# A change to a kernel

A Trainium2 kernel in raw Bass. Each change is traced through the code before it is run; then its result is given, and at the end why.

## The inputs

From the reference program:

~~~python
D_MODEL = 1024
BATCH = 1
SEQ = 256
DEPTH = 1
HEAD_DIM = 64
H_SB = 6
H_MOBA = 5
H_DSA = 5
W_SB = H_SB * HEAD_DIM
W_MOBA = H_MOBA * HEAD_DIM
W_DSA = H_DSA * HEAD_DIM
MOBA_BLOCK = 256
MOBA_TOPK = 3
MOBA_Q_CHUNK = 64
DSA_TOPK_MAX = 256
IDX_HEADS = 8
IDX_DIM = 64
Q_BLOCK = 128
D_FF = -(-8 * D_MODEL // (3 * 256)) * 256
N_BRANCH = 3
D_IN = 3 * W_SB + 3 * W_MOBA + 3 * W_DSA + IDX_HEADS * IDX_DIM + IDX_DIM + IDX_HEADS + N_BRANCH * D_MODEL
RMS_EPS = 1e-6
NEG_BIG = -1e30
ALIBI_HEADS = H_MOBA + H_DSA
kernel_name = "hybrid_sb_moba_dsa_adaln_sandwich"
_drawn_inputs = setup_inputs
def setup_inputs(seed: int = 0) -> dict:
    key = jax.random.key(seed)
    ks = jax.random.split(key, 16)
    nrm = lambda k, shape, s: jax.random.normal(k, shape, jnp.float32) * s
    L, D = DEPTH, D_MODEL
    return {
        "x": nrm(ks[0], (BATCH, SEQ, D), 1.0),
        "c": nrm(ks[1], (BATCH, D), 1.0),
        "w_ada": nrm(ks[2], (L, D, 6 * D), 0.5 * D ** -0.5),
        "b_ada": nrm(ks[3], (L, 6 * D), 0.01),
        "g_pre_mix": 1.0 + nrm(ks[4], (L, D), 0.02),
        "g_post_mix": 1.0 + nrm(ks[5], (L, D), 0.02),
        "w_in": nrm(ks[6], (L, D, D_IN), D ** -0.5),
        "b_gate": nrm(ks[7], (L, N_BRANCH * D), 0.01),
        "w_proj_sb": nrm(ks[8], (L, W_SB, D), W_SB ** -0.5),
        "w_proj_moba": nrm(ks[9], (L, W_MOBA, D), W_MOBA ** -0.5),
        "w_proj_dsa": nrm(ks[10], (L, W_DSA, D), W_DSA ** -0.5),
        "w_o": nrm(ks[11], (L, D, D), D ** -0.5),
        "g_pre_ffn": 1.0 + nrm(ks[12], (L, D), 0.02),
        "g_post_ffn": 1.0 + nrm(ks[13], (L, D), 0.02),
        "w_up": nrm(ks[14], (L, D, 2 * D_FF), D ** -0.5),
        "w_down": nrm(ks[15], (L, D_FF, D), D_FF ** -0.5),
    }
def setup_inputs(seed=0):
    import zlib
    import numpy as np
    out = dict(_drawn_inputs(seed))
    spreads = {}
    factors = {'b_ada': 2.875,
     'g_pre_mix': 2.873,
     'g_post_mix': 8.0,
     'b_gate': 21.505,
     'g_pre_ffn': 22.579,
     'g_post_ffn': 33.176}
    for name, (base, spread) in spreads.items():
        noise = np.random.default_rng([zlib.crc32(name.encode()), seed]).standard_normal(out[name].shape)
        drawn = base * np.exp(spread * noise) if base else spread * noise
        out[name] = __import__('jax').numpy.asarray(drawn.astype(out[name].dtype))
    for name, factor in factors.items():
        out[name] = (out[name] * factor).astype(out[name].dtype)
    return out
~~~

## The kernel

This version passes the check below. Parts that the changes do not touch are left out, as marked.

~~~python
from contextlib import ExitStack
import concourse.bass as bass
from concourse import mybir
F32 = mybir.dt.float32
F32R = mybir.dt.float32r
ALU = mybir.AluOpType
ACT = mybir.ActivationFunctionType
AX_X = mybir.AxisListType.X
P = 128
D = 1024
KC = D // P
S = 256
TT = S // P
HD = 64
H_SB, H_MB, H_DS, H_IX = 6, 5, 5, 8
W_SB, W_MB, W_DS, W_IX = H_SB * HD, H_MB * HD, H_DS * HD, H_IX * HD
# ... lines 17 to 19 left out
SCALE = HD ** -0.5
MASKED = -1e30
TAKEN = -3e38
LOWEST = -3.4e38
SLOPES = [2.0 ** (-8.0 * (i + 1) / (H_MB + H_DS)) for i in range(H_MB + H_DS)]
CAUSAL = 3 * P
BANK = 512
sizes = [W_SB] * 3 + [W_MB] * 3 + [W_DS] * 3 + [W_IX, HD, H_IX, 3 * D]
offs = [sum(sizes[:i]) for i in range(len(sizes))]
(O_QSB, O_KSB, O_VSB, O_QMB, O_KMB, O_VMB, O_QDS, O_KDS, O_VDS, O_QIX, O_KIX, O_WIX, O_GATE) = offs
T_QIX, T_KIX, T_QMB, T_KMB, T_QSB, T_KSB, T_QDS, T_KDS = 0, 4, 5, 8, 11, 14, 17, 20
V_MB, V_SB, V_DS = 0, W_MB, W_MB + W_SB
GATE_BLOCKS = 3 * D // BANK
MIX_BLOCKS = [(O_KIX, HD + H_IX), (O_QIX, W_IX), (O_QMB, W_MB - HD), (O_KMB - HD, HD + W_MB), (O_VMB, W_MB),
              (O_QSB, W_SB), (O_KSB, W_SB), (O_VSB, W_SB), (O_QDS, W_DS - HD), (O_KDS - HD, HD + W_DS), (O_VDS, W_DS)]
MIX_BLOCKS += [(O_GATE + BANK * i, BANK) for i in range(GATE_BLOCKS)]
KEY_BLOCKS = (3, 9)
N_MIX = len(MIX_BLOCKS)
PROJ_COLS = 256
N_PROJ = D // PROJ_COLS
B_PROJ = N_MIX
B_WO = B_PROJ + N_PROJ
B_FFN = B_WO + 2
FSTEP = 2 * P
# ... lines 44 to 50 stand in the diff
        for n, c in enumerate(range(0, cols, P)):
            units.append((b, "features", base + c, min(P, cols - c), tile + n))
    def tokens(b, what, base, cols, dest):
        for t in range(TT):
            units.append((b, what, base, cols, (t, dest)))
    def keys(b, tq, tk, cols):
        features(b, tk, cols - HD)
        units.append((b, "last head", cols - HD, P, (tk + cols // P, tq + cols // P)))
# ... lines 59 to 66 stand in the diff
    tokens(7, "values", 0, W_SB, V_SB)
    features(8, T_QDS, W_DS - HD)
    keys(9, T_QDS, T_KDS, W_DS)
    tokens(10, "values", 0, W_DS, V_DS)
    for g in range(3 * D // P):
        units.append((11 + g // 4, "gate", g % 4 * P, P, g))
    return units
UNITS = mix_units()
# ... lines 75 to 97 left out
OUTPUT_AT = {}
# ... lines 99 to 148 left out
VEC_GATE, VEC_ADA, VEC_PRE_MIX, VEC_POST_MIX, VEC_PRE_FFN, VEC_POST_FFN, VEC_END = (
    0, 3 * KC, 9 * KC, 10 * KC, 11 * KC, 12 * KC, 13 * KC)
SIGMOID_FROM = max(EXP_AT) + 1
# ... lines 152 to 165 left out
def decoder_layer(nc, x, c, w_ada, b_ada, g_pre_mix, g_post_mix, w_in, b_gate, w_proj_sb,
                  w_proj_moba, w_proj_dsa, w_o, g_pre_ffn, g_post_ffn, w_up, w_down, out):
    ctx = ExitStack()
    with ctx:
        def sb(name, shape, dt=F32, scope=ctx):
            return scope.enter_context(nc.sbuf_tensor(name, shape, dt))
        def sem(name):
            return ctx.enter_context(nc.semaphore(name))
        raw = [sb(f"raw{i}", [P, KC * BANK]) for i in range(2)]
        whi = [sb(f"whi{i}", [P, KC * BANK], F32R) for i in range(2)]
        wlo = [sb(f"wlo{i}", [P, KC * BANK], F32R) for i in range(2)]
        xt = sb("xt", [P, TT, D])
        hcut = sb("hcut", [P, KC, 2, S], F32R)
        hhi, hlo = hcut[:, :, 0, :], hcut[:, :, 1, :]
# ... lines 180 to 184 left out
        h32 = xn[:, :, :].rearrange("p t (k n) -> p (t k) n", n=S)
# ... lines 186 to 189 left out
        pick = sb("pick", [P, 2])
        crep = sb("crep", [P, KC, 32])
        col = [sb(f"col{g}", [P, 16]) for g in range(3)]
        ssq = sb("ssq", [P, 8, 2])
        var, root_, rinv = (sb(name, [P, 8]) for name in ("var", "root", "rinv"))
# ... lines 195 to 200 left out
        qk = sb("qk", [P, 3 * KC, S], scope=mix)
# ... lines 202 to 205 left out
        mrow = sb("mrow", [P, BANK], scope=mix)
# ... lines 207 to 215 left out
        vecs = sb("vecs", [P, VEC_END], scope=mix)
# ... lines 217 to 221 left out
        htmp, rootrow = [b[:, 0:S] for b in bufp], buft[0][:, 0:S]
# ... lines 223 to 226 left out
        sb("early_pad", [P, (TT + 3 * KC // 4 + N_OCH // 4) * D + (N_OCH % 4 + FULL_OCH) * S], scope=early)
        wo_early = sb("wo_early", [P, 2, D], F32R, scope=early)
        wo_last = sb("wo_last", [P, 2, D], F32R, scope=early)
        early.close()
        gated_part = ExitStack()
        sb("prod_pad", [P, TT * D + (3 * KC + N_OCH + FULL_OCH) * S + 2 * D + BANK + 4 * CAUSAL + 3 * P + 2 * TT * 8 + VEC_END],
           scope=gated_part)
# ... lines 234 to 240 stand in the diff
        gb = [None] + [sb(f"gb{g}", [P, D], scope=ffn) for g in (1, 2)]
        draw = [sb(f"draw{i}", [P, 2, D], scope=ffn) for i in range(2)]
        dhi = [sb(f"dhi{i}", [P, 2, D], F32R, scope=ffn) for i in range(2)]
        dlo = [sb(f"dlo{i}", [P, 2, D], F32R, scope=ffn) for i in range(2)]
        fsil = [sb(f"fsil{i}", [P, 2, S], scope=ffn) for i in range(2)]
        usum = sb("usum", [P, 2, S], scope=ffn)
        fhi = [sb(f"fhi{i}", [P, 2, S], F32R, scope=ffn) for i in range(2)]
        flo = [sb(f"flo{i}", [P, 2, S], F32R, scope=ffn) for i in range(2)]
        ffn.close()
        psum = ctx.enter_context(nc.psum_tensor("psum", [P, 8, BANK], F32))
        bank = [psum[:, i, :] for i in range(8)]
        B_UNIT, B_Z, B_T, B_O, B_ADA = 0, 2, 4, 6, 7
# ... lines 253 to 266 stand in the diff
        down_in = [sem(f"down_in{i}") for i in range(2)]
        x_in, c_in, stored = [sem(f"x_in{t}") for t in range(TT)], sem("c_in"), sem("stored")
        consts, qscale_set = sem("consts"), sem("qscale_set")
        w_hi, w_lo = sem("w_hi"), sem("w_lo")
        units = sem("units")
        unit_read = sem("unit_read")
        gemv = sem("gemv")
# ... lines 274 to 276 left out
        c_ready = sem("c_ready")
        act_step, dve_step = sem("act_step"), sem("dve_step")
        ss_ready, var_ready, sqrt_ready, xn_ready = sem("ss_ready"), sem("var_ready"), sem("sqrt_ready"), sem("xn_ready")
# ... lines 280 to 286 left out
        vec_in, vec_turned, vec_ready = sem("vec_in"), sem("vec_turned"), sem("vec_ready")
# ... lines 288 to 291 left out
        ln_ready, sp_ready, sp_masked, sums, a_ready, a_masked = (sem("ln_ready"), sem("sp_ready"), sem("sp_masked"),
                                                                 sem("sums"), sem("a_ready"), sem("a_masked"))
# ... lines 294 to 304 left out
        ada_dram = w_ada.rearrange("l (p k) n -> p (l k) n", k=KC)
        in_dram = w_in.rearrange("l (k p) n -> p (l k) n", p=P)
# ... lines 307 to 311 left out
        def turned_two(i):
            return bank[(6, 7, 0, 1)[i]][:, :].rearrange("p (k n) -> p k n", n=S)
        def chunk_view(bufs, ends, k):
            if k >= 6 and ends is not None:
                return ends[k - 6][:, :]
            if k >= 6:
                k -= 3
# ... lines 319 to 326 stand in the diff
                return buf[:, 0:KC * n].rearrange("p (k n) -> p k n", n=n)
            if b < B_WO:
                return buf[:, 0:N_OCH * PROJ_COLS].rearrange("p (k n) -> p k n", n=PROJ_COLS)
            if b < B_FFN:
                return buf[:, :].rearrange("p (k n) -> p k n", n=D)
            return buf[:, :].rearrange("p (k n) -> p k n", n=BANK)
        def block_parts(b):
            every = slice(None)
# ... lines 335 to 352 left out
        def wo_raw(k):
            return block_view(raw[(B_WO + k // 4) % 2], B_WO)[:, k % 4, :]
# ... lines 355 to 357 left out
            return BLOCK_DONE[b - 2] if b >= 2 else 0
        @block.sync
        def _(sp):
# ... lines 361 to 383 stand in the diff
                dst, arrived = raw[b % 2], raw_in[b % 2]
                if b < FIRST_BLOCK + 2:
                    sp.wait_ge(w_hi, (6, 2 * KC)[b - FIRST_BLOCK])
                    sp.wait_ge(w_lo, (6, 2 * KC)[b - FIRST_BLOCK])
                else:
                    sp.wait_ge(w_hi, 4 * (b - 1))
                    sp.wait_ge(w_lo, 4 * (b - 1))
                if b < N_MIX:
                    c0, n = MIX_BLOCKS[b]
                    if b in KEY_BLOCKS:
                        view = block_view(dst, b)
                        sp.dma_start(view[:, :, 0:n - HD], in_dram[:, :, c0 + HD:c0 + n]).then_inc(arrived, 16)
                        sp.dma_start(view[:, :, n - HD:n], in_dram[:, :, c0:c0 + HD]).then_inc(arrived, 16)
                    else:
                        sp.dma_start(block_view(dst, b), in_dram[:, :, c0:c0 + n]).then_inc(arrived, 16)
                elif b < B_WO:
                    c0 = PROJ_COLS * (b - B_PROJ)
                    view = block_view(dst, b)
                    cols = slice(c0, c0 + PROJ_COLS)
                    for w, k0, n, last in ((w_proj_sb, 0, 3, None), (w_proj_moba, 3, 2, 7), (w_proj_dsa, 5, 2, 8)):
                        sp.dma_start(view[:, k0:k0 + n, :],
                                     w[0, 0:n * P, cols].rearrange("(k p) n -> p k n", p=P)).then_inc(arrived, 16)
                        if last is not None:
                            for p0 in (0, HD):
                                sp.dma_start(view[p0:p0 + HD, last, :], w[0, n * P:n * P + HD, cols]).then_inc(arrived, 16)
                    if b < B_PROJ + 2:
                        load_wo(4 * (b - B_PROJ) + 3)
                else:
# ... lines 412 to 419 stand in the diff
            def load_up(i, part):
                view = block_view(raw[part], B_FFN).rearrange("p k (a n) -> p k a n", a=2)
                for a in range(2):
                    sp.dma_start(view[:, :, a, :], up_dram[:, :, bass.ds(i * FSTEP + FF * a, FSTEP)]).then_inc(raw_in[part], 16)
            def load_down(i, slot):
                sp.dma_start(draw[slot][:, :, :], down_dram[:, bass.ds(2 * i, 2), :]).then_inc(down_in[slot], 16)
            for i in range(2):
                sp.wait_ge(wo_hi_done, max(WO_RANK[4 * i + kk] for kk in range(4)))
                sp.wait_ge(wo_lo_done, max(WO_RANK[4 * i + kk] for kk in range(4)))
                load_up(i, 1 - i)
                if i == 0:
                    sp.wait_ge(units, BLOCK_DONE[B_WO - 1])
                    sp.wait_ge(merged, KC)
                load_down(i, 1 - i)
            def load_step(i, part):
                sp.wait_ge(up_hi, 4 * (i - 2))
                sp.wait_ge(up_lo, 4 * (i - 2))
                load_up(i, part)
                sp.wait_ge(d_hi, i - 1)
                sp.wait_ge(d_lo, i - 1)
                load_down(i, 1 - part)
            sp.wait_ge(up_hi, 4)
# ... lines 442 to 450 left out
            for t in range(TT):
                for n in range(2):
                    cols = slice(BANK * n, BANK * (n + 1))
                    sp.wait_ge(x_new, 4 + 2 * t + n + 1)
                    sp.dma_start(out_dram[:, t, cols], xt[:, t, cols]).then_inc(stored, 16)
            sp.wait_ge(stored, 16 * 2 * TT)
        @block.gpsimd
        def _(pool):
            pool.memset(ident[:, :], 0.0).then_inc(consts, 1)
            pool.wait_ge(consts, 1)
            pool.affine_select(out=ident[:, :], in_=ident[:, :], compare_op=ALU.not_equal, fill=1.0,
                               base=0, pattern=[[-1, P]], channel_multiplier=1).then_inc(ident_ready, 1)
            pool.memset(tri[:, :], -1.0).then_inc(consts, 1)
            pool.memset(neg1[:, :], -1.0).then_inc(consts, 1)
            pool.iota(bufa[0][:, 0:P].bitcast(mybir.dt.int32), pattern=[[1, P]], base=0, channel_multiplier=-1).then_inc(consts, 1)
            pool.iota(bufa[0][:, P:CAUSAL].bitcast(mybir.dt.int32), pattern=[[1, 2 * P]], base=-P, channel_multiplier=-1).then_inc(consts, 1)
            pool.wait_ge(consts, 5)
            pool.affine_select(out=tri[:, :], in_=tri[:, :], compare_op=ALU.is_ge, fill=0.0,
                               base=0, pattern=[[-1, P]], channel_multiplier=1).then_inc(consts, 1)
            pool.tensor_copy(dist[:, :], bufa[0][:, :].bitcast(mybir.dt.int32)).then_inc(consts, 1)
            pool.wait_ge(consts, 7)
            for c0 in (0, 2 * P):
                pool.affine_select(out=dist[:, c0:c0 + P], in_=dist[:, c0:c0 + P], compare_op=ALU.is_ge, fill=MASKED,
                                   base=0, pattern=[[-1, P]], channel_multiplier=1).then_inc(consts, 1)
            def load_part(n):
# ... lines 476 to 481 stand in the diff
                pool.dma_start(ada_part[n % 2], ada_dram[:, k, c0:c0 + D]).then_inc(part_in[n % 2], 16)
            def store_gain(g):
                pool.wait_ge(grow_ready, g)
                pool.dma_start(gain_dram[g, :].rearrange("(k p) -> k p", p=P), grow[g][:, :]).then_inc(gain_out[g], 16)
            def load_gain(g):
                pool.wait_ge(gain_out[g], 16)
                pool.dma_start(gb[g][:, :], gain_dram[g:g + 1, :].to_broadcast([P, D])).then_inc(gain_in[g], 16)
            load_part(0)
            load_part(1)
            for u in range(FIRST_UNIT, N_UNITS):
                if u == max(LOGIT_PAIR_AT):
                    pool.wait_ge(score_added, TT * H_IX)
                    for c0 in (0, 2 * P):
                        pool.affine_select(out=score[:, c0:c0 + P], in_=score[:, c0:c0 + P], compare_op=ALU.is_ge, fill=MASKED,
                                           base=0, pattern=[[-1, P]], channel_multiplier=1).then_inc(score_masked, 1)
                if u in SECOND_AT and SECOND_AT[u] in SB_NO:
# ... lines 498 to 500 left out
                    for c0 in (0, 2 * P):
                        pool.affine_select(out=buft[n % 2][:, c0:c0 + P], in_=buft[n % 2][:, c0:c0 + P], compare_op=ALU.is_gt, fill=0.0,
                                           base=0, pattern=[[1, P]], channel_multiplier=-1).then_inc(a_masked, 1)
# ... lines 504 to 527 left out
        def _(act):
            steps = [0]
            def then(ins):
                steps[0] += 1
                ins.then_inc(act_step, 1)
                act.wait_ge(act_step, steps[0])
# ... lines 534 to 561 left out
            def modulate(t):
                act.wait_ge(x_turned, 2 * t + 1)
                act.wait_ge(col_ready, 3)
                for c in range(4):
                    act.activation(hx[:, t, c, :], bank[B_TURNED[t]][:, P * c:P * (c + 1)], ACT.Identity,
                                   bias=col[1][:, 8 + c:9 + c], scale=col[2][:, c:c + 1]).then_inc(h_act, 1)
            def cut_h(t):
                tokens = slice(P * t, P * (t + 1))
                for half, ready in enumerate((h_act, h_dve)):
                    act.wait_ge(ready, 4 * (t + 1))
                    act.activation(hhi[:, 4 * half:4 * half + 4, tokens], hx[:, t, 4 * half:4 * half + 4, :],
                                   ACT.Copy).then_inc(h_hi, 1)
            def keep_gain(g):
                act.wait_ge(gain_turned, g)
                act.activation(grow[g][:, :], bank[B_ADA][0:KC, 0:P], ACT.Copy).then_inc(grow_ready, 1)
            def take_unit(u):
                b, what, c0, n, dest = UNITS[u]
                src = first_place(u) if u < FIRST_UNIT else bank[B_UNIT + u % 2]
                act.wait_ge(units, 2 * (u // 2) + 2 if u < FIRST_UNIT else u + 1)
                if what == "index keys and weights":
                    act.activation(qk[0:HD, dest, :], src[0:HD, 0:S], ACT.Copy)
                    act.activation(qk[HD:2 * HD, dest, :], src[0:HD, 0:S], ACT.Copy)
                    ins = act.activation(wixt[HD:n, :], src[HD:n, 0:S], ACT.Copy)
                elif what == "features":
                    scale = SCALE if T_QSB <= dest < T_KSB else 1.0
                    if T_QMB <= dest < T_KMB:
                        scale = qscale[0:n, dest - T_QMB:dest - T_QMB + 1]
# ... lines 589 to 597 stand in the diff
                else:
                    if u == FIRST_GATE:
                        act.wait_ge(vec_ready, 1)
                    ins = act.activation(gates[:, dest, :], src[:, 0:S], ACT.Sigmoid if u >= SIGMOID_FROM else ACT.Identity,
                                         bias=vecs[:, VEC_GATE + dest:VEC_GATE + dest + 1])
                ins.then_inc(unit_read, 1)
            for w, k0 in ((b_ada, VEC_ADA), (g_pre_mix, VEC_PRE_MIX), (b_gate, VEC_GATE),
# ... lines 605 to 608 left out
            act.wait_ge(c_in, 16)
            act.activation(csil[:, :], ccol[:, :], ACT.Silu).then_inc(c_ready, 1)
            act.wait_ge(c_ready, 1)
# ... lines 612 to 635 stand in the diff
                if k == KC - 1:
                    act.preload_act_table_set("natural_log_exp_and_others")
            for q in range(4):
                cut_hi(FIRST_BLOCK, q)
            for u in range(FIRST_UNIT):
                take_unit(u)
            for u in range(FIRST_UNIT, N_UNITS):
                for b, q in PIECES_AT.get(u, []):
# ... lines 644 to 801 left out
        def _(dve):
            steps = [0]
            def then(ins):
                steps[0] += 1
                ins.then_inc(dve_step, 1)
                dve.wait_ge(dve_step, steps[0])
# ... lines 808 to 857 left out
            def accumulate(n):
                g, k, a = ADA_PARTS[n]
                sums, part = acc[:, D * a:D * (a + 1)], ada_part[n % 2]
# ... lines 861 to 865 left out
                if k == 0:
                    ins = dve.tensor_scalar(sums, part, csil[:, 0:1], None, ALU.mult)
                else:
                    ins = dve.scalar_tensor_tensor(sums, part, csil[:, k:k + 1], sums, ALU.mult, ALU.add)
                ins.then_inc(acc_done, 1)
            def rows(g):
                dve.wait_ge(summed, g)
                dve.tensor_copy(mrow[:, :], bank[B_ADA][:, :]).then_inc(m_ready, 1)
            for i, (h, ds) in enumerate((h, ds) for ds in (0, 1) for h in (0, 2, 4)):
                for odd in range(2 if h < 4 else 1):
                    ins = dve.memset(qscale[HD * odd:HD * (odd + 1), i:i + 1], SCALE / SLOPES[2 * (h + odd) + ds])
            ins.then_inc(qscale_set, 1)
            dve.wait_ge(c_ready, 1)
            dve.tensor_copy(crep[:, :, :], csil[:, :, None].to_broadcast([P, KC, 32])).then_inc(c_ready, 1)
            dve.wait_ge(ident_ready, 1)
            dve.tensor_reduce(pick[:, :], ident[:, :].rearrange("p (b a r) -> p a b r", a=2, r=32)[:, :, :, 0], AX_X, ALU.add).then_inc(pick_ready, 1)
# ... lines 882 to 897 stand in the diff
            then(dve.tensor_tensor(t2, v2, r2, ALU.mult))
# ... lines 899 to 946 stand in the diff
            def reach(n):
                return dsel if HEADS[n][0] == "ds" else dist
            for u in range(FIRST_UNIT, N_UNITS):
                for b, q in PIECES_AT.get(u, []):
                    cut_lo(b, q)
                for k in WO_AT.get(u, []):
                    cut_wo_lo(k)
                if u == FIRST_UNIT:
                    dve.wait_ge(wix_turned, 1)
                    then(dve.tensor_copy(wix[:, :, :], bank[B_ADA][:, 0:TT * H_IX].rearrange("p (t h) -> p t h", t=TT)))
                    dve.sem_inc(wix_ready, 1)
                if u in LOGIT_PAIR_AT:
                    for h in (2 * LOGIT_PAIR_AT[u], 2 * LOGIT_PAIR_AT[u] + 1):
                        dve.wait_ge(relu_ready, h + 1)
                        if h:
                            dve.wait_ge(score_added, TT * h)
                        for t, (c0, c1) in enumerate(((0, P), (P, CAUSAL))):
                            w = wix[:, t, h:h + 1]
                            if h == 0:
                                ins = dve.tensor_scalar(score[:, c0:c1], bufp[0][:, c0:c1], w, 0.0, ALU.mult, ALU.add)
                            else:
                                ins = dve.scalar_tensor_tensor(score[:, c0:c1], bufp[h % 2][:, c0:c1], w, score[:, c0:c1],
# ... lines 969 to 1167 left out
            dve.tensor_tensor(wlo[1][:, 0:D], gsum, whi[1][:, 0:D].bitcast(F32), ALU.subtract).then_inc(gate_lo, 1)
# ... lines 1169 to 1171 left out
            for n in range(2):
                cols = slice(BANK * n, BANK * (n + 1))
                then(dve.tensor_tensor(gb[2][:, cols], gb[2][:, cols], bank[B_UP[0][n]][:, :], ALU.mult))
            for t in range(TT):
                add_residual(1, t)
        @block.tensor
        def _(pe):
            def three(dst, a, b, first, last):
# ... lines 1180 to 1210 stand in the diff
            def turn_raw_x(i):
                for t in range(TT):
                    if i == 0:
                        pe.wait_ge(x_in[t], 16)
                    for c in (2 * i, 2 * i + 1):
                        mm = pe.transpose(turned(c)[:, P * t:P * (t + 1)], xt[:, t, P * c:P * (c + 1)], ident[:, :])
# ... lines 1217 to 1223 stand in the diff
                    w, h = products[i]
                    mm = pe.matmul(first_place(u)[0:n, :], w, h[:, k, :], start=k == 0 and i == 0 and u in (1, 2, 4, 6, 8),
                                   stop=k == KC - 1 and i == 2, skip_group_check=True)
                return mm
# ... lines 1228 to 1242 left out
            def turn_gain(g):
                pe.wait_ge(col_ready, g + 1)
                pe.transpose(bank[B_ADA][0:KC, 0:P], col[g][:, GAIN_COLUMNS[g]], ident[:, :]).then_inc(gain_turned, 1)
# ... lines 1246 to 1316 left out
            def output(heads):
# ... lines 1318 to 1322 left out
                if heads[0]:
                    pe.wait_ge(o_lo, heads[0])
                for keys in range(2):
                    for n in heads:
                        h, v0 = HEADS[n][1], HEADS[n][4]
                        p0, a = HD * (h % 2), buft[n % 2]
                        dst, cols = bank[B_O][p0:p0 + HD, :], slice(v0 + HD * h, v0 + HD * (h + 1))
                        if keys == 0:
                            pe.matmul(dst[:, 0:S], v[:, 0, cols], a[:, 0:S], start=True, stop=False, skip_group_check=True)
                        else:
                            pe.matmul(dst[:, P:S], v[:, 1, cols], a[:, S:CAUSAL], start=False, stop=True,
                                      skip_group_check=True).then_inc(o_ready, 1)
            pe.wait_ge(ident_ready, 1)
            for i in range(4):
# ... lines 1337 to 1373 stand in the diff
                pe.wait_ge(chunk_lo, k + 1)
                for u in range(FIRST_UNIT):
                    mm = first_unit(u, k)
                    if k == KC - 1:
# ... lines 1378 to 1387 stand in the diff
                    pe.wait_ge(col_ready, 1)
                    for t in range(TT):
                        mm = pe.transpose(bank[B_ADA][:, H_IX * t:H_IX * (t + 1)], wixt[HD:HD + H_IX, P * t:P * (t + 1)],
# ... lines 1391 to 1556 left out
def kernel(**inputs):
# ... lines 1558 to 1563 left out
    for name in _INS:
        a = _np.ascontiguousarray(inputs[name])
        arrays[f"in_{name}_dram"] = a
        args.append(nc.dram_tensor(f"in_{name}_dram", a.shape, _mybir.dt.from_np(a.dtype), kind="ExternalInput").ap())
    for i, (shape, dtype) in enumerate(_OUTS):
        dt = _mybir.dt.from_np(_np.dtype(dtype))
        args.append(nc.dram_tensor(f"out_{i}_dram", shape, dt, kind="ExternalOutput").ap())
# ... lines 1571 to 1573 left out
~~~

## The check

Each version is built for the chip and then run in the instruction-level simulator with its race detector on. The run must end, and the outputs must be finite and agree with the reference within bounds. A version can fail by a data race, a semaphore race, a deadlock, NaN or inf, wrong values, a read of memory that it has not written, or a refusal by the build. The simulator fills memory that was never written with NaN and refuses most reads of bytes that still belong to an earlier tile.

## Change 1, to the kernel above

~~~diff
--- before.py
+++ after.py
@@ -44,7 +44,16 @@
 N_FFN = FF // FSTEP
 FIRST_BLOCK, FIRST_UNIT = 4, 10
 Q_COLS, CHUNK_COLS = W_IX + HD + H_IX, W_IX + HD + H_IX + 2 * W_MB
-CHUNK_BASE = [W_IX, 0, Q_COLS, Q_COLS + W_MB - HD]
+CHUNK_BASE = [W_IX, 0, Q_COLS, Q_COLS + W_MB]
+FRONT_UNITS = 5
+PORTION = [0, 3, 6, KC]
+N_PORTIONS = len(PORTION) - 1
+ADA_COLS = 3 * P
+def portion_of(k):
+    return max(g for g in range(N_PORTIONS) if PORTION[g] <= k)
+def columns_made(k):
+    g = portion_of(k)
+    return 4 * g + (2 if k == PORTION[g] else 4)
 def mix_units():
     units = []
     def features(b, tile, cols, base=0):
@@ -59,8 +68,9 @@
     units.append((0, "index keys and weights", 0, HD + H_IX, T_KIX))
     features(1, T_QIX, W_IX)
     features(2, T_QMB, W_MB - HD)
-    features(3, T_KMB, W_MB - HD)
-    units.append((3, "last head", W_MB - HD, P, (T_QMB + W_MB // P, T_KMB + W_MB // P)))
+    heads = [(T_QMB + h // 2, HD * (h % 2)) for h in range(H_MB)] + [(T_KMB + h // 2, HD * (h % 2)) for h in range(H_MB)]
+    for n in range(H_MB - 1, 2 * H_MB, 2):
+        units.append((3, "two heads", HD * (n - H_MB), P, (heads[n], heads[n + 1])))
     tokens(4, "values", 0, W_MB, V_MB)
     features(5, T_QSB, W_SB)
     features(6, T_KSB, W_SB)
@@ -234,7 +244,7 @@
         prod = [sb(f"prod{i}", [P, 3, S], scope=gated_part) for i in range(2)]
         gated_part.close()
         start = ExitStack()
-        ada = sb("ada", [P, KC, 2, BANK], scope=start)
+        ada = sb("ada", [P, KC, 2, ADA_COLS], scope=start)
         end_hi, end_lo = [[sb(f"end_{name}{i}", [P, CHUNK_COLS], F32R, scope=start) for i in range(2)] for name in ("hi", "lo")]
         start.close()
         ffn = ExitStack()
@@ -253,14 +263,14 @@
         B_Y = ((6, 0), (4, 6))
         B_TURNED = (2, 4)
         B_UP = ((2, 3), (0, 1))
-        ada_in, mod_first = [sem(f"ada_in{p}") for p in range(KC)], sem("mod_first")
-        chunk_in = [sem(f"chunk_in{k}") for k in range(KC)]
+        ada_in, mod_first, mod_cols = [sem(f"ada_in{p}") for p in range(KC // 2)], sem("mod_first"), sem("mod_cols")
+        front_in, back_in = [[sem(f"{name}_in{k}") for k in range(KC)] for name in ("front", "back")]
         ident_ready, pick_ready = sem("ident_ready"), sem("pick_ready")
         x_kept_act, x_kept_dve = sem("x_kept_act"), sem("x_kept_dve")
         x_raw_turned, root_ready, root_turned, rootrow_ready = (sem("x_raw_turned"), sem("root_ready"), sem("root_turned"),
                                                                 sem("rootrow_ready"))
-        row_kept, mod_turned, tmp_ready, chunk_hi, chunk_lo, chunk_done = (
-            sem("row_kept"), sem("mod_turned"), sem("tmp_ready"), sem("chunk_hi"), sem("chunk_lo"), sem("chunk_done"))
+        row_kept, mod_turned, x_scaled, tmp_ready, chunk_hi, chunk_lo, chunk_done = (
+            sem("row_kept"), sem("mod_turned"), sem("x_scaled"), sem("tmp_ready"), sem("chunk_hi"), sem("chunk_lo"), sem("chunk_done"))
         wo_in = [sem(f"wo_in{k}") for k in range(KC)]
         part_in = [sem(f"part_in{i}") for i in range(2)]
         raw_in = [sem(f"raw_in{i}") for i in range(2)]
@@ -319,8 +329,10 @@
             return bufs[k // 3][:, CHUNK_COLS * (k % 3):CHUNK_COLS * (k % 3 + 1)]
         def first_place(u):
             return bank[u // 2][:, S * (u % 2):S * (u % 2 + 1)]
-        def mod_columns(half):
-            return bank[6 + half][:, 0:KC].rearrange("p (c a) -> p a c", a=2)
+        def mod_columns(first, n):
+            return bank[7 if first else 6][:, 0:2 * n].rearrange("p (c a) -> p a c", a=2)
+        def front_cols(front):
+            return slice(0, Q_COLS) if front else slice(Q_COLS, CHUNK_COLS)
         def block_view(buf, b):
             if b < N_MIX:
                 n = MIX_BLOCKS[b][1]
@@ -361,23 +373,21 @@
             sp.dma_start(ccol[:, :], c.rearrange("b (p k) -> p (b k)", k=KC)).then_inc(c_in, 16)
             for t in range(TT):
                 sp.dma_start(xt[:, t, :], x_dram[:, t, :]).then_inc(x_in[t], 16)
-            def load_ada(half):
+            def load_ada(g):
+                c0, c1 = P * PORTION[g], P * PORTION[g + 1]
                 for p in range(KC // 2):
-                    if half:
-                        sp.wait_ge(gemv, p + 1)
+                    if g:
+                        sp.wait_ge(gemv, (KC // 2) * (g - 1) + p + 1)
                     for a in range(2):
-                        cols = slice(D * a + BANK * half, D * a + BANK * (half + 1))
-                        sp.dma_start(ada[:, 2 * p:2 * p + 2, a, :], ada_dram[:, 2 * p:2 * p + 2, cols]).then_inc(ada_in[4 * half + p], 16)
+                        sp.dma_start(ada[:, 2 * p:2 * p + 2, a, 0:c1 - c0],
+                                     ada_dram[:, 2 * p:2 * p + 2, D * a + c0:D * a + c1]).then_inc(ada_in[p], 16)
             def load_chunk(k):
                 if k >= 6:
                     sp.wait_ge(w_hi, 2 * (k - 2))
                     sp.wait_ge(w_lo, 2 * (k - 2))
                 view = chunk_view(raw, None, k)
-                sp.dma_start(view[:, 0:Q_COLS], in_dram[:, k, O_QIX:O_QIX + Q_COLS]).then_inc(chunk_in[k], 16)
-                heads = in_dram[:, k, O_QMB:O_QMB + 2 * W_MB].rearrange("p (a n) -> p a n", a=2)
-                pairs, last = view[:, Q_COLS:CHUNK_COLS - P], view[:, CHUNK_COLS - P:CHUNK_COLS]
-                sp.dma_start(pairs.rearrange("p (a n) -> p a n", a=2), heads[:, :, 0:W_MB - HD]).then_inc(chunk_in[k], 16)
-                sp.dma_start(last.rearrange("p (a n) -> p a n", a=2), heads[:, :, W_MB - HD:W_MB]).then_inc(chunk_in[k], 16)
+                sp.dma_start(view[:, 0:Q_COLS], in_dram[:, k, O_QIX:O_QIX + Q_COLS]).then_inc(front_in[k], 16)
+                sp.dma_start(view[:, Q_COLS:CHUNK_COLS], in_dram[:, k, O_QMB:O_QMB + 2 * W_MB]).then_inc(back_in[k], 16)
             def load_wo(k):
                 sp.dma_start(wo_raw(k), wo_dram[:, k, :]).then_inc(wo_in[k], 16)
             def load(b):
@@ -412,8 +422,8 @@
                     for kk in range(3):
                         load_wo(4 * (b - B_WO) + kk)
             for k in range(KC):
-                if k % 4 == 0:
-                    load_ada(k // 4)
+                if k in PORTION:
+                    load_ada(portion_of(k))
                 load_chunk(k)
             for b in range(FIRST_BLOCK, B_FFN):
                 load(b)
@@ -476,6 +486,7 @@
                 g, k, a = ADA_PARTS[n]
                 if n < 2:
                     pool.wait_ge(tmp_ready, KC)
+                    pool.wait_ge(chunk_hi, KC)
                 else:
                     pool.wait_ge(acc_done, n - 1)
                 c0 = D * (2 * g + a)
@@ -589,9 +600,13 @@
                     elif T_QDS <= dest < T_KDS:
                         scale = qscale[0:n, 3 + dest - T_QDS:4 + dest - T_QDS]
                     ins = act.activation(qk[0:n, dest, :], src[0:n, 0:S], ACT.Copy, scale=scale)
+                elif what == "two heads":
+                    for part, (tile, p0) in enumerate(dest):
+                        scale = SCALE / SLOPES[8] if tile == T_QMB + 2 else 1.0
+                        ins = act.activation(qk[p0:p0 + HD, tile, :], src[HD * part:HD * (part + 1), 0:S], ACT.Copy, scale=scale)
                 elif what == "last head":
                     for part in range(2):
-                        scale = {T_QMB + 2: SCALE / SLOPES[8], T_QDS + 2: SCALE / SLOPES[9]}.get(dest[part], 1.0)
+                        scale = SCALE / SLOPES[9] if dest[part] == T_QDS + 2 else 1.0
                         ins = act.activation(qk[0:HD, dest[part], :], src[HD * part:HD * (part + 1), 0:S], ACT.Copy, scale=scale)
                 elif what == "values":
                     ins = act.activation(v[:, dest[0], dest[1]:dest[1] + n], src[:, 0:n], ACT.Copy)
@@ -612,24 +627,42 @@
             load_roots()
             act.wait_ge(x_in[0], 16)
             act.activation(squares0[0], xt[:, 0, :], ACT.Square, accum_out=ssq[:, 0, 0:1]).then_inc(ss_ready, 2)
+            act.wait_ge(var_ready, 2)
+            act.activation(root_[:, 0:TT], var[:, 0:TT], ACT.Sqrt).then_inc(sqrt_ready, 2)
             for i in (0, 2):
                 act.wait_ge(x_raw_turned, i + 1)
                 act.activation(h32[:, 2 * i:2 * i + 2, :], turned_two(i), ACT.Copy).then_inc(x_kept_act, 1)
-            act.wait_ge(var_ready, 2)
-            act.activation(root_[:, 0:TT], var[:, 0:TT], ACT.Sqrt).then_inc(sqrt_ready, 2)
-            def keep_row(half):
-                act.wait_ge(gemv, 4 * half + 4)
-                if half:
-                    act.wait_ge(mod_turned, half)
-                act.activation(mrow[:, :], bank[5][:, :], ACT.Copy).then_inc(row_kept, 1)
-            keep_row(0)
+            def keep_row(g, c0, c1):
+                act.wait_ge(gemv, (KC // 2) * (g + 1))
+                if g:
+                    act.wait_ge(mod_turned, g)
+                act.activation(mrow[:, P * c0:P * c1], bank[5][:, P * c0:P * c1], ACT.Copy).then_inc(row_kept, 1)
+            def chunk_cut_hi(k, front):
+                act.wait_ge((front_in if front else back_in)[k], 16)
+                cols = front_cols(front)
+                act.activation(chunk_view(whi, end_hi, k)[:, cols], chunk_view(raw, None, k)[:, cols], ACT.Copy).then_inc(w_hi, 1)
+            def chunk_h_hi(k):
+                act.wait_ge(mod_cols, columns_made(k))
+                act.wait_ge(x_scaled, k + 1)
+                act.activation(hhi[:, k, :], h32[:, k, :], ACT.Identity, bias=col[0][:, k:k + 1],
+                               scale=col[0][:, KC + k:KC + k + 1]).then_inc(chunk_hi, 1)
             for k in range(KC):
-                act.wait_ge(chunk_in[k], 48)
-                act.activation(chunk_view(whi, end_hi, k), chunk_view(raw, None, k), ACT.Copy).then_inc(w_hi, 2)
-                if k == 4:
-                    keep_row(1)
-                act.wait_ge(tmp_ready, k + 1)
-                act.activation(hhi[:, k, :], htmp[k % 2], ACT.Identity, bias=col[0][:, k:k + 1]).then_inc(chunk_hi, 1)
+                if k in PORTION:
+                    g = portion_of(k)
+                    n = PORTION[g + 1] - k
+                    keep_row(g, 0, 1)
+                    if g:
+                        keep_row(g, 1, n)
+                    chunk_cut_hi(k, True)
+                    chunk_h_hi(k)
+                    chunk_cut_hi(k, False)
+                    if g == 0:
+                        keep_row(g, 1, n)
+                else:
+                    act.wait_ge(front_in[k], 16)
+                    act.wait_ge(back_in[k], 16)
+                    act.activation(chunk_view(whi, end_hi, k), chunk_view(raw, None, k), ACT.Copy).then_inc(w_hi, 2)
+                    chunk_h_hi(k)
                 if k == 2:
                     act.wait_ge(consts, 3)
                     act.activation(ones[:, :], neg1[:, :], ACT.Copy, scale=-1.0).then_inc(ones_set, 1)
@@ -882,16 +915,11 @@
             dve.wait_ge(x_in[1], 16)
             dve.tensor_tensor_reduce(squares0[1], xt[:, 1, :], xt[:, 1, :], 1.0, 0.0, ALU.mult, ALU.add,
                                      ssq[:, 0, 1:2]).then_inc(ss_ready, 2)
-            for i in (1, 3):
-                dve.wait_ge(x_raw_turned, i + 1)
-                dve.tensor_copy(h32[:, 2 * i:2 * i + 2, :], turned_two(i)).then_inc(x_kept_dve, 1)
-            dve.wait_ge(vec_turned, 1)
-            then(dve.tensor_copy(vecs[:, :], bank[4][:, 0:VEC_END]))
             dve.wait_ge(ss_ready, 4)
             then(dve.tensor_scalar(var[:, 0:TT], ssq[:, 0, :], 1.0 / D, EPS, ALU.mult, ALU.add))
             dve.sem_inc(var_ready, 2)
-            then(dve.tensor_scalar(vecs[:, VEC_ADA + KC:VEC_ADA + 2 * KC], vecs[:, VEC_ADA + KC:VEC_ADA + 2 * KC], 1.0, None, ALU.add))
-            dve.sem_inc(vec_ready, 1)
+            dve.wait_ge(x_raw_turned, 2)
+            dve.tensor_copy(h32[:, 2:4, :], turned_two(1)).then_inc(x_kept_dve, 1)
             dve.wait_ge(sqrt_ready, 2)
             v2, r2, t2 = var[:, 0:TT], rinv[:, 0:TT], root_[:, 0:TT]
             then(dve.reciprocal(r2, t2))
@@ -899,48 +927,68 @@
             then(dve.tensor_tensor(t2, t2, r2, ALU.mult))
             then(dve.tensor_scalar(t2, t2, -0.5, 1.5, ALU.mult, ALU.add))
             dve.tensor_tensor(r2, r2, t2, ALU.mult).then_inc(root_ready, 1)
+            dve.wait_ge(x_raw_turned, 4)
+            dve.tensor_copy(h32[:, 6:8, :], turned_two(3)).then_inc(x_kept_dve, 1)
+            dve.wait_ge(vec_turned, 1)
+            then(dve.tensor_copy(vecs[:, :], bank[4][:, 0:VEC_END]))
+            scale_bias = vecs[:, VEC_ADA + KC:VEC_ADA + 2 * KC]
+            then(dve.scalar_tensor_tensor(scale_bias, scale_bias, 1.0, vecs[:, VEC_PRE_MIX:VEC_PRE_MIX + KC], ALU.add, ALU.mult))
+            dve.sem_inc(vec_ready, 1)
             dve.wait_ge(root_turned, 1)
-            dve.tensor_copy(rootrow, bank[3][:, S:2 * S]).then_inc(rootrow_ready, 1)
-            def chunk_cut_lo(k):
-                dve.wait_ge(w_hi, 2 * (k + 1))
-                dve.tensor_tensor(chunk_view(wlo, end_lo, k), chunk_view(raw, None, k),
-                                  chunk_view(whi, end_hi, k).bitcast(F32), ALU.subtract).then_inc(w_lo, 2)
-            def chunk_columns(c0, c1):
-                n, sums = c1 - c0, mod_columns(int(c0 in (0, 4)))[:, :, c0 % 4:c0 % 4 + c1 - c0]
+            then(dve.tensor_copy(rootrow, bank[3][:, S:2 * S]))
+            dve.sem_inc(rootrow_ready, 1)
+            def scale_x(c0, c1):
+                i = c0 // 2
+                dve.wait_ge(x_kept_dve if i % 2 else x_kept_act, i // 2 + 1)
+                dve.tensor_tensor(h32[:, c0:c1, :], h32[:, c0:c1, :], rootrow[:, None, :].to_broadcast([P, c1 - c0, S]),
+                                  ALU.mult).then_inc(x_scaled, c1 - c0)
+            scale_x(0, 1)
+            scale_x(1, 2)
+            for c in range(2, KC, 2):
+                scale_x(c, c + 2)
+            def chunk_cut_lo(k, front):
+                dve.wait_ge(w_hi, 2 * k + (1 if front else 2))
+                cols = front_cols(front)
+                dve.tensor_tensor(chunk_view(wlo, end_lo, k)[:, cols], chunk_view(raw, None, k)[:, cols],
+                                  chunk_view(whi, end_hi, k)[:, cols].bitcast(F32), ALU.subtract).then_inc(w_lo, 1)
+            def first_columns(k):
+                dve.wait_ge(mod_first, portion_of(k) + 1)
+                sums, base = mod_columns(True, 1), VEC_ADA + KC + k
+                dve.tensor_scalar(col[0][:, KC + k:KC + k + 1], sums[:, 1, :], vecs[:, VEC_PRE_MIX + k:VEC_PRE_MIX + k + 1],
+                                  vecs[:, base:base + 1], ALU.mult, ALU.add).then_inc(mod_cols, 1)
+                dve.tensor_tensor(col[0][:, k:k + 1], sums[:, 0, :], vecs[:, VEC_ADA + k:VEC_ADA + k + 1], ALU.add).then_inc(mod_cols, 1)
+            def other_columns(c0, c1):
+                dve.wait_ge(mod_turned, portion_of(c0) + 1)
+                n, sums = c1 - c0, mod_columns(False, c1 - c0)
                 scale, base = col[0][:, KC + c0:KC + c1], VEC_ADA + KC + c0
-                then(dve.tensor_tensor(scale, sums[:, 1, :], vecs[:, base:base + n], ALU.add))
-                then(dve.tensor_tensor(scale, scale, vecs[:, VEC_PRE_MIX + c0:VEC_PRE_MIX + c1], ALU.mult))
-                then(dve.tensor_tensor(col[0][:, c0:c1], sums[:, 0, :], vecs[:, VEC_ADA + c0:VEC_ADA + c1], ALU.add))
-            def chunk_scaled(k):
-                if k == 0:
-                    dve.wait_ge(rootrow_ready, 1)
-                if k % 4 < 2:
-                    dve.wait_ge(x_kept_act, k // 4 + 1)
+                then(dve.tensor_tensor(scale, sums[:, 1, :], vecs[:, VEC_PRE_MIX + c0:VEC_PRE_MIX + c1], ALU.mult))
+                dve.tensor_tensor(scale, scale, vecs[:, base:base + n], ALU.add).then_inc(mod_cols, 1)
+                dve.tensor_tensor(col[0][:, c0:c1], sums[:, 0, :], vecs[:, VEC_ADA + c0:VEC_ADA + c1], ALU.add).then_inc(mod_cols, 1)
+            def chunk_h(k):
+                dve.wait_ge(mod_cols, columns_made(k))
+                dve.wait_ge(x_scaled, k + 1)
+                if k >= 2:
+                    dve.wait_ge(chunk_lo, k - 1)
+                dve.tensor_scalar(htmp[k % 2], h32[:, k, :], col[0][:, KC + k:KC + k + 1], col[0][:, k:k + 1],
+                                  ALU.mult, ALU.add).then_inc(tmp_ready, 1)
+            def chunk_rest(k):
+                dve.wait_ge(tmp_ready, k + 1)
+                dve.wait_ge(chunk_hi, k + 1)
+                dve.tensor_tensor(hlo[:, k, :], htmp[k % 2], hhi[:, k, :].bitcast(F32), ALU.subtract).then_inc(chunk_lo, 1)
+            for k in range(KC):
+                if k in PORTION:
+                    first_columns(k)
+                chunk_h(k)
+                if k in PORTION:
+                    chunk_cut_lo(k, True)
+                    chunk_rest(k)
+                    chunk_cut_lo(k, False)
+                    other_columns(k + 1, PORTION[portion_of(k) + 1])
                 else:
-                    dve.wait_ge(x_kept_dve, k // 4 + 1)
-                if k >= 2:
-                    dve.wait_ge(chunk_hi, k - 1)
-                dve.scalar_tensor_tensor(htmp[k % 2], h32[:, k, :], col[0][:, KC + k:KC + k + 1], rootrow,
-                                         ALU.mult, ALU.mult).then_inc(tmp_ready, 1)
-            def chunk_rest(k):
-                dve.wait_ge(chunk_hi, k + 1)
-                dve.scalar_tensor_tensor(hlo[:, k, :], htmp[k % 2], col[0][:, k:k + 1], hhi[:, k, :].bitcast(F32),
-                                         ALU.add, ALU.subtract).then_inc(chunk_lo, 1)
-            for k in range(KC):
-                if k == 0:
-                    dve.wait_ge(mod_first, 1)
-                    chunk_columns(0, 1)
-                elif k == KC // 2:
-                    chunk_cut_lo(k)
-                    dve.wait_ge(mod_turned, 2)
-                    chunk_columns(4, 8)
-                chunk_scaled(k)
-                if k != KC // 2:
-                    chunk_cut_lo(k)
-                chunk_rest(k)
-                if k == 0:
-                    dve.wait_ge(mod_turned, 1)
-                    chunk_columns(1, 4)
+                    dve.wait_ge(w_hi, 2 * k + 2)
+                    dve.tensor_tensor(chunk_view(wlo, end_lo, k), chunk_view(raw, None, k),
+                                      chunk_view(whi, end_hi, k).bitcast(F32), ALU.subtract).then_inc(w_lo, 2)
+                    chunk_rest(k)
             dve.sem_inc(col_ready, 1)
             for q in range(4):
                 cut_lo(FIRST_BLOCK, q)
@@ -1180,31 +1228,34 @@
                 pe.matmul(dst, a[0], b[0], start=first, stop=False)
                 pe.matmul(dst, a[0], b[1], start=False, stop=False)
                 return pe.matmul(dst, a[1], b[0], start=False, stop=last)
-            def row_products(half, p):
-                pe.wait_ge(ada_in[4 * half + p], 32)
-                if half == 0 and p == 0:
-                    pe.wait_ge(c_ready, 2)
-                elif p == 0:
-                    pe.wait_ge(row_kept, half)
+            def row_products(g, p):
+                pe.wait_ge(ada_in[p], 32 * (g + 1))
+                n = P * (PORTION[g + 1] - PORTION[g])
+                if p == 0:
+                    if g:
+                        pe.wait_ge(row_kept, 2 * g)
+                    else:
+                        pe.wait_ge(c_ready, 2)
                 for odd in range(2):
                     for a in range(2):
                         p0 = 64 * odd + 32 * a
-                        mm = pe.matmul(bank[5][p0:p0 + 32, :], crep[:, 2 * p + odd, :], ada[:, 2 * p + odd, a, :],
+                        mm = pe.matmul(bank[5][p0:p0 + 32, 0:n], crep[:, 2 * p + odd, :], ada[:, 2 * p + odd, a, 0:n],
                                        start=p == 0, stop=p == KC // 2 - 1, tile_position=(0, p0))
                 mm.then_inc(gemv, 1)
-            def turn_row(half):
-                pe.wait_ge(row_kept, half + 1)
-                if half == 0:
+            def turn_first(g):
+                pe.wait_ge(row_kept, 2 * g + 1)
+                if g == 0:
                     pe.wait_ge(pick_ready, 1)
                     pe.wait_ge(x_kept_act, 1)
                     pe.wait_ge(x_kept_dve, 1)
-                for c in range(4):
-                    dst = bank[7 if half or c == 0 else 6]
-                    mm = pe.matmul(dst[:, 2 * c:2 * c + 2], mrow[:, P * c:P * (c + 1)], pick[:, :], start=True, stop=True)
-                    if half == 0 and c == 0:
-                        mm.then_inc(mod_first, 1)
+                pe.matmul(bank[7][:, 0:2], mrow[:, 0:P], pick[:, :], start=True, stop=True).then_inc(mod_first, 1)
+            def turn_others(g):
+                pe.wait_ge(row_kept, 2 * g + 2)
+                for c in range(1, PORTION[g + 1] - PORTION[g]):
+                    mm = pe.matmul(bank[6][:, 2 * c - 2:2 * c], mrow[:, P * c:P * (c + 1)], pick[:, :], start=True, stop=True)
                 mm.then_inc(mod_turned, 1)
-            PRODUCTS_AT = {(2, 9): (0, 1), (3, 5): (2, 3)}
+            PRODUCTS_AT = {(1, 9): ((1, 0), (1, 1)), (2, 4): ((1, 2),), (2, 5): ((1, 3),), (4, 5): ((2, 0), (2, 1)), (5, 2): ((2, 2), (2, 3))}
+            TURN_ROW_AT = {(2, 8): 1, (5, 6): 2}
             def warm_up(n):
                 for _ in range(n):
                     pe.transpose(bank[2][:, 0:P], ident[:, :], ident[:, :])
@@ -1217,7 +1268,7 @@
                 mm.then_inc(x_raw_turned, 1)
             def first_unit(u, k, passes=(0, 1, 2)):
                 b, what, c0, n, dest = UNITS[u]
-                base = CHUNK_COLS - P if what == "last head" else CHUNK_BASE[b] + c0
+                base = CHUNK_BASE[b] + c0
                 wh, wl = [chunk_view(x, ends, k)[:, base:base + n] for x, ends in ((whi, end_hi), (wlo, end_lo))]
                 products = ((wh, hhi), (wh, hlo), (wl, hhi))
                 for i in passes:
@@ -1337,37 +1388,53 @@
                 turn_raw_x(i)
             pe.wait_ge(vec_in, 16 * 6)
             pe.transpose(bank[4][:, 0:VEC_END], vec_rows[:, :], ident[0:VEC_END, 0:VEC_END]).then_inc(vec_turned, 1)
-            for p in range(KC // 2):
-                row_products(0, p)
-                if p < KC // 2 - 1:
-                    warm_up(8)
+            row_products(0, 0)
             pe.wait_ge(root_ready, 1)
             for t in range(TT):
                 mm = pe.transpose(bank[3][:, S + P * t:S + P * (t + 1)], rinv[:, t:t + 1].to_broadcast([P, P]), ident[:, :])
             mm.then_inc(root_turned, 1)
-            turn_row(0)
+            warm_up(6)
+            row_products(0, 1)
+            warm_up(8)
+            row_products(0, 2)
+            warm_up(8)
+            row_products(0, 3)
+            turn_first(0)
             warm_up(4)
-            first_order = [1, 0] + list(range(2, FIRST_UNIT))
-            pe.wait_ge(w_hi, 2)
-            pe.wait_ge(chunk_hi, 1)
-            for u in first_order:
-                if u == 1:
-                    pe.wait_ge(x_kept_act, 2)
-                elif u == 2:
-                    pe.wait_ge(x_kept_dve, 2)
-                elif u == 6:
-                    pe.wait_ge(rootrow_ready, 1)
-                elif u == 8:
-                    pe.wait_ge(vec_ready, 1)
-                first_unit(u, 0, (0,))
-            pe.wait_ge(w_lo, 2)
-            for u in first_order:
-                first_unit(u, 0, (2,))
-            pe.wait_ge(chunk_lo, 1)
-            for u in first_order:
-                mm = first_unit(u, 0, (1,))
-            mm.then_inc(chunk_done, 1)
-            for k in range(1, KC):
+            order = [1, 0] + list(range(2, FIRST_UNIT))
+            def first_of_portion(k):
+                g = portion_of(k)
+                pe.wait_ge(chunk_hi, k + 1)
+                for u in order:
+                    if u == order[0]:
+                        pe.wait_ge(w_hi, 2 * k + 1)
+                    elif u == FRONT_UNITS:
+                        pe.wait_ge(w_hi, 2 * k + 2)
+                    if k == 0 and u == 1:
+                        pe.wait_ge(x_kept_act, 2)
+                    elif k == 0 and u == 2:
+                        pe.wait_ge(x_kept_dve, 2)
+                    elif k == 0 and u == 6:
+                        pe.wait_ge(rootrow_ready, 1)
+                    elif k == 0 and u == 8:
+                        pe.wait_ge(vec_ready, 1)
+                    first_unit(u, k, (0,))
+                if g == 0:
+                    turn_others(0)
+                pe.wait_ge(w_lo, 2 * k + 1)
+                for u in order[0:FRONT_UNITS]:
+                    first_unit(u, k, (2,))
+                pe.wait_ge(chunk_lo, k + 1)
+                for u in order:
+                    first_unit(u, k, (1,))
+                pe.wait_ge(w_lo, 2 * k + 2)
+                for u in order[FRONT_UNITS:]:
+                    mm = first_unit(u, k, (2,))
+                mm.then_inc(chunk_done, 1)
+            for k in range(KC):
+                if k in PORTION:
+                    first_of_portion(k)
+                    continue
                 pe.wait_ge(w_hi, 2 * (k + 1))
                 pe.wait_ge(w_lo, 2 * (k + 1))
                 pe.wait_ge(chunk_hi, k + 1)
@@ -1378,10 +1445,11 @@
                         mm.then_inc(units, 1)
                     elif u == FIRST_UNIT - 1:
                         mm.then_inc(chunk_done, 1)
-                    for p in PRODUCTS_AT.get((k, u), ()):
-                        row_products(1, p)
-                    if (k, u) == (3, 9):
-                        turn_row(1)
+                    for g, p in PRODUCTS_AT.get((k, u), ()):
+                        row_products(g, p)
+                    if (k, u) in TURN_ROW_AT:
+                        turn_first(TURN_ROW_AT[k, u])
+                        turn_others(TURN_ROW_AT[k, u])
             for u in range(FIRST_UNIT, N_UNITS):
                 unit(u)
                 if u == FIRST_UNIT:
~~~

### Trace

1. Hunks in order.
- Constants: `CHUNK_BASE[3]` moves to `Q_COLS + W_MB`. New are PORTION [0,3,6,8], `columns_made` and ADA_COLS 384.
- Units: block 3 becomes "two heads" units.
- `ada` shrinks from 512 to 384 columns.
- Semaphores: `ada_in` is cut to 4; `front_in`/`back_in`, `mod_cols` and `x_scaled` are added.
- SP: `load_ada` runs per portion; chunks load by two DMAs.
- Pool: `load_part` gains a `chunk_hi` wait.
- ACT: root moves earlier; `keep_row` is split; `chunk_cut_hi` and `chunk_h_hi` are added.
- DVE: reordered; `scale_x`, `first_columns`, `other_columns`, `chunk_h`, `chunk_rest`.
- PE: `row_products`, `turn_first`, `turn_others` and the portion loop.

2. Units. H_MB = 5, so `heads` has 10 entries, and n = 4, 6, 8 gives c0 = HD*(n-5) = -64, 64, 192. Block 3 base is 584+320 = 904, so the ranges are 840..967, 968..1095 and 1096..1223. CHUNK_COLS = 584+640 = 1224, so the last one ends exactly at the end. Q head 4 lies at 584+256 = 840, which fits heads[4] = (T_QMB+2, 0); heads[5] = (T_KMB, 0) is K head 0 at 904. Then n=6 gives K heads 1 and 2, with dests (8,64) and (9,0); n=8 gives K heads 3 and 4, dests (9,64) and (10,0). The count is 1+4+2+3 = 10 = FIRST_UNIT, as before. The Q scale for tile T_QMB+2 is SCALE/SLOPES[8]; the old dictionary had the same value.

3. ACT writes `qk[p0:p0+HD]` from `src[HD*part:...]`: for n=6, part 0 reads PSUM partitions 0..63 and writes 64..127. The same kind of shift stands in "index keys and weights". Two or three writes precede one `unit_read` increment on the last; the queue is FIFO and the same form stood in "last head". Does any reader of K tiles depend on unit numbers? K heads 0..3 now finish in units 7..9, all below FIRST_UNIT and all taken before u=10. Units 8 and 9 were last in both forms.

4. Space. `ada` shrinks by 8*2*128*4 = 8192 bytes, and the `end_` buffers behind it move down by that amount. They lie in the `start` scope over the ffn region. Neighbour overlap: `ada_part`, `acc` and the buffers whose definitions are left out may be aliases. Pool's new wait `chunk_hi >= KC` orders the part loads after all of ACT's hhi reads of h32, since `tmp_ready` alone does not cover the one for k=7. The place of `ada_part` itself is not printed. `end_hi` and `end_lo` are read by PE until `chunk_done` 7 for chunk 6 and until `units` 10 for chunk 7; which of the buffers not printed overlay them at the new address cannot be seen.

5. SP `load_ada(g)`: for g=1, `gemv >= p+1`; for g=2, `gemv >= 4+p+1`. Each p has two DMAs, so `ada_in[p]` reaches 32(g+1). Portion g's p DMAs issue only after the row products of g-1 for p, and those waited for 32*g on the same semaphore, so no increments mix. `c1-c0` = 384, 384, 256. Order on SP: chunks 0-2, ada(1), chunks 3-5, ada(2), chunk 6. Chunk 6 waits for `w_hi` 8 and `w_lo` 8.

6. Deadlock search at k=6. `load_ada(2)` needs gemv 5..8, which are the row products of portion 1: (1,9) gives p 0 and 1, (2,4) p 2, (2,5) p 3. These need `ada_in` 64 and, at p=0, `row_kept >= 2`. Portion-0 rows: `keep_row(0,0,1)` before chunk 0 and `keep_row(0,1,3)` after its back cut give 2. `load_ada(1)` needs gemv 1..4, from portion 0. No cycle appears. Portion 2 products at (4,5) and (5,2) need `row_kept >= 4`: ACT at k=3 runs `keep_row(1,0,1)` and `keep_row(1,1,3)`, which wait for gemv 8 (products done at (2,5)) and `mod_turned >= 1` (`turn_others(0)` in k=0). So 4 is reached before ACT's chunk 3. TURN_ROW_AT (2,8) runs `turn_first(1)`, needing `row_kept` 3, and `turn_others(1)`, needing 4. ACT reaches k=3 after `chunk_h_hi(2)` and the k=2 `ones`. PE in k=2 has passed `chunk_hi` 3, so this completes. At (5,6), gemv is 12 after (5,2); ACT at k=6 waits for gemv 12 and `mod_turned` 2, and both are met.

7. `mrow` overwrites. `keep_row(1,0,1)` writes mrow[0:128], read by `turn_first(0)`. Its wait `mod_turned >= 1` comes from `turn_others(0)`, later on PE, and matmuls complete in order. `keep_row(0,1,3)` writes columns 128..383 only, disjoint from `turn_first(0)`'s read. Bank 5: `row_products(1,0)` starts after `row_kept` 2, so ACT's reads are done. But bank 5 as a whole: units 0..9 occupy banks 0..4, so bank 5 is free of them.

8. Bank 5 read by ACT in `keep_row(0,1,n)` while PE runs chunk 0: PE writes banks 0..4 and 6, so nothing meets there. Warm-ups write bank 2: transposed x sits in banks 6, 7, 0, 1, `vec` in 4, root in bank 3, so bank 2 has no reader before unit 4.

9. Banks 6 and 7. `turn_first(0)` waits for `x_kept_act >= 1` (bank 6) and `x_kept_dve >= 1` (bank 7). `turn_others(0)` writes bank 6. `first_columns(0)` reads bank 7 after `mod_first` 1. `turn_first(1)` writes bank 7 at (2,8): is DVE's read at k=0 done? PE waited for `chunk_hi` 3, and through it `mod_cols >= columns_made(2)` = 4, so both first columns (2 increments) are complete and `other_columns(1,3)`'s read of bank 6 is too. `turn_first(2)` at (5,6) follows `chunk_hi` 6, hence `mod_cols >= 8`. Closed.

10. `columns_made`: k=0 gives 2; k=1,2 give 4; k=3 gives 6; 4,5 give 8; 6 gives 10; 7 gives 12. DVE emits 2+2 per portion, in that order. In `other_columns`, the scale increment follows a `then` product. For n=2 (portion 1), columns 4 and 5; PE's c in 1..2 writes bank 6 columns 0..3, `(c a) -> p a c` with a=2. Fits. In portion 2, n=1 and bank 6 columns 0..1 fit.

11. Arithmetic. Scale = sums*pre + (ada_scale+1)*pre, where `scale_bias` is made by `scalar_tensor_tensor(ADD 1, MULT pre)`; the old form was (sum + ada+1)*pre. Equal. Does anyone else read vecs[VEC_ADA+KC..2KC] expecting 1+b? The later gains use other columns; the readers of col[1], col[2] are left out, but that range belongs to the mix scale only. h = h32*rootrow*scale+shift, as before. hlo = htmp - hhi, with htmp from DVE and hhi from ACT's rounded evaluation: both compute the same affine, so the difference captures the rounding.

12. `scale_x` in place: h32 parts 0-1 wait for `x_kept_act` 1, 2-3 for dve 1, 4-5 for act 2, 6-7 for dve 2, and i//2+1 agrees. `x_scaled` ends at 8, and each step c increments by its own width. h32 aliases `xn`; squares buffers are unprinted. `rootrow` is `buft[0]`, written with `then`. `rootrow` is read only in `scale_x`, all eight before `chunk_h(0)`, while ACT reads h32 after `x_scaled`.

13. ACT reordering: ACT now waits for `var_ready` 2 before keeping bank 6. DVE's var needs `ss_ready` 4 = ACT's square plus its own. DVE's first copy then needs `x_raw_turned` 2 from PE, unconditional on ACT. `sqrt_ready` comes before ACT's copies. PE's root transposes wait for `root_ready`, and now precede `row_products(0,1)`; DVE reaches it without PE's rows. No cycle. Bank 3 upper half is read by `rootrow`; PE's u=6 waits for `rootrow_ready`. Bank 4's `vec` copy precedes u=8 by `vec_ready`.

14. Bank 3 holds root at S.. while unit 6 with `start` clears bits; unit 7 then overwrites. Starts for u in (1,2,4,6,8) at k=0: order [1,0,2..9] with pass 0 first, i=0. Unit 0 has no start, yet bank 0's bits are cleared by u=1, and u=1 covers 128 partitions. Unit 0 waits nothing itself, but u=1 waits for `x_kept_act >= 2`, which covers bank 0.

15. `order[0:5]` = [1,0,2,3,4], the front (units 0..4 lie within Q_COLS = 584: 0 at 512, 1..4 at 0..511). At u == FRONT_UNITS = 5 it waits for `w_hi` 2k+2, and 5..9 read back columns. Unit 5 is MB Q at 584. Good. PE's pass 0 at k=3 waits for `w_hi` 7: before, ACT made 2*3 plus the front one.

16. Deadlock within k=0: does `turn_others(0)`, needing `row_kept` 2, come before PE's front (2)? ACT: cut front, hhi, cut back, keep_row(0,1,3). No dependence on PE past `turn_first(0)`. DVE `chunk_rest(0)` needs `chunk_hi` 1; `chunk_cut_lo(0,False)` needs `w_hi` 2. `other_columns` needs `mod_turned` 1. Clean. At k=3 DVE's `first_columns(3)` needs `mod_first` 2 from (2,8), which needs `chunk_lo` 3 and `w_lo` 6, all earlier.

17. `htmp` reuse: `chunk_h(2)` writes htmp[0] after `chunk_lo >= 1`. Raw reuse for chunk 6 at slot 3: `w_hi` and `w_lo` 8 mean chunks 0..3 cut; k=3's two halves make 8. Chunk 7 waits for 10. Slots for whi at 6, 7 use `end_`. SP's load of block 4 waits for `w_hi >= 6`, block 5 for 16; counts stay two per chunk.

18. `col_ready` is incremented after `chunk_rest(7)` with only `sem_inc`; col[0] columns were settled by the `mod_cols` wait in `chunk_h(7)`. `turn_gain` follows. Race on semaphore values: `w_hi` is ACT-only, `w_lo` DVE-only, `mod_cols` DVE-only, `x_scaled` DVE-only.

19. Weighing. Every new wait has a matching count, and bank, row and column reuse closes. The riskiest new access is the row-7 bank reuse at `turn_first(1)`, closed by `act.wait_ge(mod_cols, columns_made(k))` through `chunk_hi`. What stays open is the moved `end_` addresses against buffers not printed. A pass is the likelier forecast.

Verdict before the run: it passes the check (chance of passing: 73 in 100).

### Result

The version passed the check. It also gave the right result on a Trainium2 chip.

## Why change 1 passed

A near version failed with a semaphore race:

~~~text
SemaphoreRace: Activation (I-448) waits for semaphore $106 chunk_in0 >= 16, which can be met by SP (I-63) (incremented it to 16) and also by SP (I-64) (incremented it to 32): on hardware the wait may pass after either.
~~~

From that version to this one:

~~~diff
--- before.py
+++ after.py
@@ -265,5 +265,5 @@
         B_UP = ((2, 3), (0, 1))
         ada_in, mod_first, mod_cols = [sem(f"ada_in{p}") for p in range(KC // 2)], sem("mod_first"), sem("mod_cols")
-        chunk_in = [sem(f"chunk_in{k}") for k in range(KC)]
+        front_in, back_in = [[sem(f"{name}_in{k}") for k in range(KC)] for name in ("front", "back")]
         ident_ready, pick_ready = sem("ident_ready"), sem("pick_ready")
         x_kept_act, x_kept_dve = sem("x_kept_act"), sem("x_kept_dve")
@@ -387,6 +387,6 @@
                     sp.wait_ge(w_lo, 2 * (k - 2))
                 view = chunk_view(raw, None, k)
-                sp.dma_start(view[:, 0:Q_COLS], in_dram[:, k, O_QIX:O_QIX + Q_COLS]).then_inc(chunk_in[k], 16)
-                sp.dma_start(view[:, Q_COLS:CHUNK_COLS], in_dram[:, k, O_QMB:O_QMB + 2 * W_MB]).then_inc(chunk_in[k], 16)
+                sp.dma_start(view[:, 0:Q_COLS], in_dram[:, k, O_QIX:O_QIX + Q_COLS]).then_inc(front_in[k], 16)
+                sp.dma_start(view[:, Q_COLS:CHUNK_COLS], in_dram[:, k, O_QMB:O_QMB + 2 * W_MB]).then_inc(back_in[k], 16)
             def load_wo(k):
                 sp.dma_start(wo_raw(k), wo_dram[:, k, :]).then_inc(wo_in[k], 16)
@@ -639,5 +639,5 @@
                 act.activation(mrow[:, P * c0:P * c1], bank[5][:, P * c0:P * c1], ACT.Copy).then_inc(row_kept, 1)
             def chunk_cut_hi(k, front):
-                act.wait_ge(chunk_in[k], 16 if front else 32)
+                act.wait_ge((front_in if front else back_in)[k], 16)
                 cols = front_cols(front)
                 act.activation(chunk_view(whi, end_hi, k)[:, cols], chunk_view(raw, None, k)[:, cols], ACT.Copy).then_inc(w_hi, 1)
@@ -660,5 +660,6 @@
                         keep_row(g, 1, n)
                 else:
-                    act.wait_ge(chunk_in[k], 32)
+                    act.wait_ge(front_in[k], 16)
+                    act.wait_ge(back_in[k], 16)
                     act.activation(chunk_view(whi, end_hi, k), chunk_view(raw, None, k), ACT.Copy).then_inc(w_hi, 2)
                     chunk_h_hi(k)
~~~

The change cuts a portion's first chunk in two: `chunk_cut_hi(k, True)` reads only columns `0:Q_COLS`, while the second DMA of that chunk may still be running. The rule, from the DMA skill page: a DMA's 16 increments come from engines that finish independently, completion is not FIFO per issuing engine, and two DMAs in flight on one semaphore can fill a partial count together.

The near version had both loads increment `chunk_in[k]` and waited `16 if front else 32`. The message names that pair for `chunk_in0`: SP (I-63) incrementing to 16 and SP (I-64) to 32, either able to meet ACT's wait for 16. The front cut could then read raw columns that have not landed.

The passing version holds through `act.wait_ge((front_in if front else back_in)[k], 16)`, with a separate semaphore on each DMA, so 16 means exactly that half. Each `front_in[k]` and `back_in[k]` serves one DMA, so no later load mixes in.

The kernel before the change also shared `chunk_in[k]`, among three DMAs, but its only printed wait was for 48, the full sum, where order does not matter. `ada_in[p]` still shares two DMAs safely: its waits are at `32 * (g + 1)`, and the next portion's loads wait for `gemv`. That stale columns would corrupt the result on a chip is not run.

The trace in hindsight. The forecast was right. A statement in step 11 is false: it says that the readers of `col[1]` and `col[2]` are left out, but ACT's `modulate` is printed and reads both; the code that fills them is left out. The decisive risk was hardly tested: step 1 only notes that "`front_in`/`back_in`" are added and "chunks load by two DMAs", and step 18's list of single-incrementer semaphores omits both, so step 19's "Every new wait has a matching count" is unsupported there, though true. Step 5 came nearest: it applied the right reasoning to `ada_in`, where 32(g+1) is a full sum. The counts in steps 2, 6, 10 and 17 recompute. Step 4 rested on left-out lines (`ada_part`, the overlays of `end_hi` and `end_lo`), as did step 11 on the unprinted code that fills `col[1]` and `col[2]`; the pass settles these doubts for the simulator, and the right result on the chip agrees.

To carry over. When a change lets a consumer start after the first of several DMAs that shared one semaphore, check that each separately awaited DMA has its own semaphore; a shared one is sound only if each increment that a wait does not count is ordered after that wait or after the increments that it counts.
